# A change to a kernel

A Trainium2 kernel in raw Bass. Each change is traced through the code before it is run; then its result is given, and at the end why.

## The inputs

From the reference program:

~~~python
D_MODEL = 1024
BATCH = 1
SEQ = 512
DEPTH = 2
DEC_BATCH = 8
DEC_SEQ = 8
PAST_LEN = 4096
PAGE_SIZE = 128
POOL_WIDTH = D_MODEL // 2
POOL_WINDOWS = (2, 4, 8, 16)
POOL_GROUPS = len(POOL_WINDOWS)
POOL_GROUP_DIM = POOL_WIDTH // POOL_GROUPS
POOL_BUF = max(POOL_WINDOWS) - 1
RET_WIDTH = D_MODEL - POOL_WIDTH
RET_HEADS = 4
RET_HEAD_DIM = RET_WIDTH // RET_HEADS
RET_CHUNK = 128
ROPE_BASE = 10000.0
IN_WIDTH = POOL_WIDTH + 4 * RET_WIDTH
N_EXPERT_GROUPS = 4
EXPERTS_PER_GROUP = 4
N_EXPERTS = N_EXPERT_GROUPS * EXPERTS_PER_GROUP
EXPERT_TOP_K = 2
D_EXPERT = D_MODEL // 4
RMS_EPS = 1e-6
GN_EPS = 1e-5
kernel_name = "hybrid_pool_retention_hmoe_step"
_drawn_inputs = setup_inputs
def setup_inputs(seed: int = 0) -> dict:
    key = jax.random.key(seed)
    ks = jax.random.split(key, 20)
    f32 = jnp.float32
    nrm = lambda k, s, sc: jax.random.normal(k, s, f32) * sc
    return {
        "x_prompt": nrm(ks[0], (BATCH, SEQ, D_MODEL), 1.0),
        "x_sample": nrm(ks[1], (DEC_BATCH, DEC_SEQ, D_MODEL), 1.0),
        "cache_pool": nrm(ks[2], (DEPTH, DEC_BATCH, POOL_BUF, POOL_WIDTH), 1.0),
        "state_ret": nrm(ks[3], (DEPTH, DEC_BATCH, RET_HEADS, RET_HEAD_DIM, RET_HEAD_DIM), 0.5),
        "norm_mix": 1.0 + nrm(ks[4], (DEPTH, D_MODEL), 0.02),
        "w_in": nrm(ks[5], (DEPTH, D_MODEL, IN_WIDTH), D_MODEL ** -0.5),
        "w_pool": nrm(ks[6], (DEPTH, POOL_GROUPS, POOL_GROUP_DIM, POOL_GROUP_DIM), POOL_GROUP_DIM ** -0.5),
        "pool_scale": 1.0 + nrm(ks[7], (DEPTH, POOL_WIDTH), 0.1),
        "ret_gn": 1.0 + nrm(ks[8], (DEPTH, RET_WIDTH), 0.02),
        "w_out": nrm(ks[9], (DEPTH, D_MODEL, D_MODEL), D_MODEL ** -0.5),
        "norm_ffn": 1.0 + nrm(ks[10], (DEPTH, D_MODEL), 0.02),
        "w_router_group": nrm(ks[11], (DEPTH, D_MODEL, N_EXPERT_GROUPS), D_MODEL ** -0.5),
        "b_router_group": nrm(ks[12], (DEPTH, N_EXPERT_GROUPS), 0.01),
        "w_router_expert": nrm(ks[13], (DEPTH, D_MODEL, N_EXPERTS), D_MODEL ** -0.5),
        "b_router_expert": nrm(ks[14], (DEPTH, N_EXPERTS), 0.01),
        "w_gate": nrm(ks[15], (DEPTH, N_EXPERTS, D_MODEL, D_EXPERT), D_MODEL ** -0.5),
        "w_up": nrm(ks[16], (DEPTH, N_EXPERTS, D_MODEL, D_EXPERT), D_MODEL ** -0.5),
        "w_down": nrm(ks[17], (DEPTH, N_EXPERTS, D_EXPERT, D_MODEL), D_EXPERT ** -0.5),
        "norm_final": 1.0 + nrm(ks[18], (D_MODEL,), 0.02),
    }
def setup_inputs(seed=0):
    import zlib
    import numpy as np
    out = dict(_drawn_inputs(seed))
    spreads = {}
    factors = {'ret_gn': 3.214, 'b_router_group': 2.782, 'b_router_expert': 11.819, 'norm_final': 8.385}
    for name, (base, spread) in spreads.items():
        noise = np.random.default_rng([zlib.crc32(name.encode()), seed]).standard_normal(out[name].shape)
        drawn = base * np.exp(spread * noise) if base else spread * noise
        out[name] = __import__('jax').numpy.asarray(drawn.astype(out[name].dtype))
    for name, factor in factors.items():
        out[name] = (out[name] * factor).astype(out[name].dtype)
    return out
~~~

## The kernel

This version passes the check below. Parts that the changes do not touch are left out, as marked.

~~~python
from contextlib import ExitStack
import numpy as np
import concourse.bass as bass
from concourse import mybir
ALU = mybir.AluOpType
ACT = mybir.ActivationFunctionType
AX = mybir.AxisListType
F32 = mybir.dt.float32
F32R = mybir.dt.float32r
BF16 = mybir.dt.bfloat16
I32 = mybir.dt.int32
U32 = mybir.dt.uint32
P = 128
D = 1024
SEQ, DECB, DECS, PAST = 512, 8, 8, 4096
NL = 2
KC = D // P
NT = 5
LAST = NT - 1
NSAMP = DECB * DECS
TOK = NT * P
PW = 512
NH = 4
# ... lines 24 to 28 left out
UW = 16 + SEQ + DECB * 24
WIN_STEPS, WOUT_STEPS = 5 * KC, 2 * KC
# ... lines 31 to 36 left out
def constant_tables():
# ... lines 38 to 47 left out
    def decay(chunk):
# ... lines 49 to 85 left out
def build(nc, a, o):
# ... lines 87 to 89 left out
    with ctx:
# ... lines 91 to 96 left out
        def tile(name, shape, dt=F32, off=None):
            size = int(np.prod(shape[1:])) * (2 if dt == BF16 else 4)
            return nc.alloc_sbuf_tensor_at(name, shape, dt, offset=place(size) if off is None else off)
# ... lines 100 to 106 left out
        gnrow = tile("gnrow", [P, PW])
        cpn = tile("cpn", [DECB * BUF, PW])
        wr = tile("wr", [P, KC, 20])
        wrh = tile("wrh", [P, KC, 20], F32R)
        wrl = tile("wrl", [P, KC, 20], F32R)
# ... lines 112 to 115 left out
        e0 = place(24 * 1024)
# ... lines 117 to 124 left out
        region = place(40 * 1024)
        hT = tile("hT", [P, KC, TOK], F32R, off=region)
        lT = tile("lT", [P, KC, TOK], F32R, off=region + 20 * 1024)
# ... lines 128 to 134 left out
        pidx = tile("pidx", [P, NT * NE], U32, off=region + 4096 * 9 + 3072)
        tidx = tile("tidx", [P, NT * NE], U32, off=region + 4096 * 9 + 3072 + 320)
        tmpf = tile("tmpf", [P, NT * NE], off=region + 4096 * 9 + 3072 + 640)
        hgT = tile("hgT", [P, KC, P], off=region + 4096 * 6)
        actT = tile("actT", [P, 2, P], off=region + 4096 * 9 + 1024)
        back = [tile(f"back{i}", [P, D], off=shared + 4096 * i) for i in range(2 * NT)]
# ... lines 141 to 152 stand in the diff
            rt[0] += (int(np.prod(shape[1:])) * (2 if dt == BF16 else 4) + 31) // 32 * 32
            assert rt[0] <= r12 + 12 * 1024
# ... lines 155 to 163 left out
        both = [route(f"both{k}", [P, NT, NE]) for k in range(2)]
# ... lines 165 to 177 left out
        bnst = tile("bnst", [P, NH, 6])
        mv = tile("mv", [P, NH, 2])
        gnrt = tile("gnrt", [P, NH])
# ... lines 181 to 187 stand in the diff
        hP = tile("hP", [P, NH, TOK], F32R, off=e0)
        lP = tile("lP", [P, NH, TOK], F32R, off=e0 + 10 * 1024)
        uT = tile("uT", [P, UW])
        dT = tile("dT", [P, TOK])
        edge = tile("edge", [P, 16])
        wa = place(2 * UW * 4)
        winA = tile("winA", [P, UW], off=wa)
# ... lines 195 to 201 stand in the diff
        tab_d = nc.dram_tensor("tab_d", (TOK * NE, 1), U32).ap()
        def sem(name):
# ... lines 204 to 215 stand in the diff
        whi = sem("whi"); wlo = sem("wlo"); wpe = sem("wpe"); zmm = sem("zmm")
        zfree = [sem(f"zfree{i}") for i in range(ZB)]
        xmm = sem("xmm"); xw = sem("xw"); sg_done = sem("sg_done")
        ut_done = sem("ut_done"); uT_done = sem("uT_done"); win_done = sem("win_done"); d_done = sem("d_done")
        yp_done = sem("yp_done"); phi = sem("phi"); plo = sem("plo")
        rope = sem("rope"); kd_done = sem("kd_done"); qk_tr = sem("qk_tr"); qk_ev = sem("qk_ev"); qd_done = sem("qd_done")
        sc_mm = sem("sc_mm"); sc_ev = sem("sc_ev"); o_mm = sem("o_mm"); kv_mm = sem("kv_mm"); s_upd = sem("s_upd")
# ... lines 223 to 229 stand in the diff
        dhi = sem("dhi"); dlo = sem("dlo"); dpe = sem("dpe")
        t_mm = sem("t_mm"); hg_hi = sem("hg_hi"); hg_lo = sem("hg_lo"); silu_done = sem("silu_done")
        act_done = sem("act_done"); at_mm = sem("at_mm"); at_hi = sem("at_hi"); at_lo = sem("at_lo")
        yA = sem("yA"); yV = sem("yV")
# ... lines 234 to 240 stand in the diff
                return v.rearrange("p (a b) -> p a b", a=shape[0])
            if len(shape) == 2:
                return v.rearrange("p (a b c) -> p a b c", a=shape[0], b=shape[1])
            return v
        ident = c("ident")
        OFFS = {"q": 0, "k": 1, "v": 2, "g": 3}
        def zq(t, name):
            return z[:, t, OFFS[name], :]
        def heads(ap):
            return ap.rearrange("p (h d) -> p h d", h=NH)
        def over(ap, n, dim=1):
            v = ap.unsqueeze(dim)
            shape = list(v.shape)
            shape[dim] = n
            return v.to_broadcast(shape)
        ZUSES = [len(range(b, 5 * NT, ZB)) for b in range(ZB)]
        EUSES = [len(range(s, NE, 3)) for s in range(3)]
        def z_there(eng, L, g, t):
            m = 5 * g + t
            eng.wait_ge(zfree[m % ZB], L * ZUSES[m % ZB] + m // ZB + 1)
# ... lines 261 to 264 left out
        def experts(eng, body):
# ... lines 266 to 269 left out
            with eng.Fori(0, (LOOP1 - LOOP0) // 3) as i:
# ... lines 271 to 273 left out
                at(e)
        def first(e):
# ... lines 276 to 281 stand in the diff
            L, s = divmod(S, W_STEPS)
            g, k = divmod(s, KC)
            if k < KC - 1:
                eng.wait_ge(wpe, (W_STEPS * L // KC + g) * (KC - 1) + k + 1)
            elif g < 5:
                eng.wait_ge(zmm, 5 * NT * L + NT * (g + 1))
            else:
                eng.wait_ge(xmm, 2 * NT * L + NT * (g - 4))
        block = ctx.enter_context(nc.Block())
        @block.sync
        def _(sp):
# ... lines 293 to 363 left out
            for L in range(NL):
# ... lines 365 to 400 left out
                for s in range(3):
                    sp.wait_ge(y_sc[s], 16 * EUSES[s] * (L + 1))
# ... lines 403 to 414 stand in the diff
            def link(ins):
                chain[0] += 1
                ins.then_inc(pool_chain, 1)
                pool.wait_ge(pool_chain, chain[0])
# ... lines 419 to 421 left out
            pool.memset(dT[:, SEQ + NSAMP:TOK], 0.0).then_inc(ready0, 1)
            pool.wait_ge(cst_ld, 48)
            def rope_tile(L, t):
                for qk in (0, 1):
                    z_there(pool, L, 1 + qk, t)
                    v = z[:, t, qk, :].rearrange("p (h s d) -> p h s d", h=NH, s=2)
                    cs, sn, ns = (c(n, NT)[:, t, :] for n in ("cos", "sin", "nsin"))
                    cosb = cs.unsqueeze(1).unsqueeze(1).to_broadcast([P, NH, 2, HALF])
                    pool.tensor_tensor(ropA[:, :, :, :], v, cosb, ALU.mult)
                    pool.tensor_tensor(ropB[:, :, 0, :], v[:, :, 1, :], over(ns, NH), ALU.mult)
                    link(pool.tensor_tensor(ropB[:, :, 1, :], v[:, :, 0, :], over(sn, NH), ALU.mult))
                    last = pool.tensor_tensor(v, ropA[:, :, :, :], ropB[:, :, :, :], ALU.add)
                    if qk == 0:
# ... lines 435 to 440 stand in the diff
                                        in_offset=bass.IndirectOffsetOnAxis(ap=tidx[:, e:e + 1], axis=0),
                                        bounds_check=TOK - 1, oob_is_err=False).then_inc(gat[s], 16)
            def scatter(L, e):
# ... lines 444 to 446 left out
                pool.indirect_dma_start(out=y_d, out_offset=bass.IndirectOffsetOnAxis(ap=pidx[:, e:e + 1], axis=0),
                                        in_=y[s][:, :], in_offset=None,
                                        bounds_check=2 * TOK - 1, oob_is_err=False).then_inc(y_sc[s], 16)
# ... lines 450 to 459 stand in the diff
                        pool.wait_ge(d_done, NH * L + g)
                    if g == NH - 1:
                        for t in range(2):
                            rope_tile(L, t)
                    pool.wait_ge(uT_done, 3 * (NH * L + g + 1))
                    src = uT
                    for r in range(g + 1):
                        dst = (winA, winB)[r % 2]
                        n = 1 << r
                        lo = 2 * n - 1
                        pool.tensor_tensor(dst[:, lo:UW], src[:, lo:UW], src[:, lo - n:UW - n], ALU.add).then_inc(win_done, 1)
                        w += 1
# ... lines 472 to 485 stand in the diff
                pool.wait_ge(slots_done, L + 1)
                pool.wait_ge(tab_init, 16 * (L + 1))
                for i in range(2 * NT):
                    pool.indirect_dma_start(out=tab_d, out_offset=bass.IndirectOffsetOnAxis(ap=slot_u[:, i // NT, i % NT:i % NT + 1], axis=0),
                                            in_=ints[:, i:i + 1], in_offset=None,
                                            bounds_check=TOK * NE - 1, oob_is_err=False).then_inc(slot_sc, 16)
# ... lines 492 to 511 left out
                with pool.If(n > P):
# ... lines 513 to 515 left out
                    with pool.Fori(1, NT) as turn:
                        with pool.Fori(0, NE) as e:
# ... lines 518 to 520 left out
                            pool.indirect_dma_start(out=hg[0][:, :], out_offset=None, in_=xn_d,
                                                    in_offset=bass.IndirectOffsetOnAxis(ap=gidx[:, 0:1], axis=0),
                                                    bounds_check=TOK - 1, oob_is_err=False).then_inc(v["g"], 16)
# ... lines 524 to 526 left out
                            pool.indirect_dma_start(out=y_d, out_offset=bass.IndirectOffsetOnAxis(ap=sidx[:, 0:1], axis=0),
                                                    in_=y[0][:, :], in_offset=None,
                                                    bounds_check=2 * TOK - 1, oob_is_err=False).then_inc(v["sc"], 16)
                            pool.wait_ge(v["sc"], 16 * (col - NE + 1))
                with pool.Else():
                    pool.wait_ge(t_mm, NE * (L + 1))
# ... lines 533 to 539 stand in the diff
            def norm_root(n, t):
                if n == 0:
                    sc.wait_ge(x_ld[t], 16)
                    sc.wait_ge(ready0, 5)
# ... lines 544 to 550 stand in the diff
                sc.wait_ge(sq_done, NT * n + t + 1)
                sc.activation(rms[:, t:t + 1], ss[:, t:t + 1], ACT.Sqrt, bias=eps[:, 0:1], scale=1.0 / D).then_inc(rms_done, 1)
            def norm_hi(n, t):
# ... lines 554 to 559 stand in the diff
                    sc.activation(hT[:, 4 * half:4 * half + 4, t * P:(t + 1) * P], tr_bank(n, i).rearrange("p (k c) -> p k c", k=4),
                                  ACT.Copy).then_inc(hi_done, 1)
# ... lines 562 to 576 left out
            def z_evac(L, g, tiles):
                for t in tiles:
                    m = 5 * g + t
                    sc.wait_ge(zmm, 25 * L + m + 1)
                    dst = unat[:, t, :] if g == 0 else z[:, t, g - 1, :]
# ... lines 582 to 619 left out
            def pool_u(L, g):
                if g or L:
                    sc.wait_ge(d_done, NH * L + g)
                sc.wait_ge(ut_done, NH * L + g + 1)
                samp = uT[:, 16 + SEQ:].rearrange("p (b w) -> p b w", b=DECB)
                sc.activation(uT[:, 16:16 + SEQ], ps[6][:, :], ACT.Copy).then_inc(uT_done, 1)
                sc.activation(samp[:, :, 16:24], ps[7][:, 0:NSAMP].rearrange("p (b s) -> p b s", b=DECB), ACT.Copy).then_inc(uT_done, 1)
                sc.activation(samp[:, :, 1:16], ps[7][:, P:P + DECB * BUF].rearrange("p (b s) -> p b s", b=DECB), ACT.Copy).then_inc(uT_done, 1)
            def pool_hi(L, g):
                sc.wait_ge(small_ld, 128 * (L + 1))
# ... lines 630 to 635 stand in the diff
                        w_hi(L, s)
                norm(2 * L)
# ... lines 638 to 662 stand in the diff
                for s in range(WIN_STEPS + SPL, W_STEPS):
# ... lines 664 to 666 left out
                for t in range(2):
                    sc.wait_ge(xn_st[t], 16 * (L + 1))
                sc.wait_ge(gdone, L + 1)
                sc.activation(gex[:, :, :], gd[:, :, :], ACT.Exp).then_inc(gexp, 1)
# ... lines 671 to 695 left out
            for t in range(NT):
# ... lines 697 to 701 left out
                else:
                    sc.dma_start(o["y_sample"].rearrange("b s d -> (b s) d"), xn[0][t][0:NSAMP, :]).then_inc(xn_st[t], 16)
            for t in range(NT):
                sc.wait_ge(xn_st[t], 16 * (NL + 1))
        def pool_mix(pe, L, g):
            pe.wait_ge(d_done, NH * L + g + 1)
            pe.matmul(ps[6][:, :], wpool[:, g, :], dT[:, 0:SEQ], start=True, stop=True)
            pe.matmul(ps[7][:, 0:P], wpool[:, g, :], dT[:, SEQ:TOK], start=True, stop=True).then_inc(yp_done, 1)
        def on_t(pe, L, t):
            pe.wait_ge(on_done, NT * L + t + 1)
# ... lines 712 to 718 stand in the diff
            def transposes(n, t):
# ... lines 720 to 785 left out
            def wout_mm(L, s, t):
# ... lines 787 to 791 left out
                h, l = (hP, lP) if k < NH else (hT, lT)
                last = three(ps[m % 8][:, :], h[:, k, t * P:(t + 1) * P], l[:, k, t * P:(t + 1) * P],
                             wh[S % SPL][:, :], wl[S % SPL][:, :], k == 0, k == KC - 1)
                if k == KC - 1:
# ... lines 796 to 801 stand in the diff
                    if t + 1 < NT:
# ... lines 803 to 806 left out
                for s in range(RAW, WIN_STEPS):
# ... lines 808 to 814 stand in the diff
                            pe.wait_ge(small_ld, 128 * (L + 1))
                            pe.wait_ge(cst_ld, 48)
                        else:
                            pe.wait_ge(plo, 8 * L + 2 * (g - 1))
                        for t in range(LAST):
# ... lines 820 to 893 stand in the diff
                pe.wait_ge(s_new, NH * (L + 1))
                for s in range(2 * KC - SPL):
# ... lines 896 to 946 left out
                pe.wait_ge(yV, NE * (L + 1))
# ... lines 948 to 954 stand in the diff
            v = x[:, t, n * 512:(n + 1) * 512]
            ve.tensor_tensor(v, v, ps[m % 8][:, :], ALU.add).then_inc(xw, 1)
        def routing(ve, L, link, gu_lo):
# ... lines 958 to 1011 left out
        def _(ve):
            chain = [0]
            def link(ins):
                chain[0] += 1
                ins.then_inc(dve_chain, 1)
                ve.wait_ge(dve_chain, chain[0])
            def norm_lo(n, t):
                for half in range(2):
                    i = 2 * t + half
                    ve.wait_ge(hi_done, 10 * n + i + 1)
                    dst = (slice(None), slice(4 * half, 4 * half + 4), slice(t * P, (t + 1) * P))
# ... lines 1023 to 1081 left out
            def pool_d(L, g):
# ... lines 1083 to 1093 left out
                ve.scalar_tensor_tensor(out=dT[:, SEQ:SEQ + NSAMP].rearrange("p (b s) -> p b s", b=DECB), in0=ws, scalar=inv, in1=us,
                                        op0=ALU.mult, op1=ALU.subtract).then_inc(d_done, 1)
            def pool_lo(L, g):
                ve.wait_ge(phi, 8 * L + 2 * g + 1)
                ve.scalar_tensor_tensor(out=lP[:, g, 0:SEQ], in0=ps[6][:, :], scalar=pscale[:, g:g + 1], in1=hP[:, g, 0:SEQ].bitcast(F32),
                                        op0=ALU.mult, op1=ALU.subtract).then_inc(plo, 1)
                ve.wait_ge(phi, 8 * L + 2 * g + 2)
                ve.scalar_tensor_tensor(out=lP[:, g, SEQ:TOK], in0=ps[7][:, 0:P], scalar=pscale[:, g:g + 1], in1=hP[:, g, SEQ:TOK].bitcast(F32),
                                        op0=ALU.mult, op1=ALU.subtract).then_inc(plo, 1)
            def combine(L, t):
# ... lines 1104 to 1114 stand in the diff
                    for s in range(RAW):
                        w_lo(L, s)
                    norm(2 * L, lambda t: combine(L - 1, t))
                else:
                    norm(0)
                    ve.wait_ge(cst_ld, 48)
# ... lines 1121 to 1203 stand in the diff
                    if s == WIN_STEPS + KC + 3:
                        for t in range(NT):
                            x_add(ve, L, 0, t)
                norm(2 * L + 1, lambda t: x_add(ve, L, 1, t))
                routing(ve, L, link, gu_lo)
# ... lines 1209 to 1235 left out
    host.update(cst=cst, tri=tri.astype(ml_dtypes.bfloat16), ints=ints)
# ... lines 1237 to 1243 left out
~~~

## The check

Each version is built for the chip and then run in the instruction-level simulator with its race detector on. The run must end, and the outputs must be finite and agree with the reference within bounds. A version can fail by a data race, a semaphore race, a deadlock, NaN or inf, wrong values, a read of memory that it has not written, or a refusal by the build. The simulator fills memory that was never written with NaN and refuses most reads of bytes that still belong to an earlier tile.

## Change 1, to the kernel above

~~~diff
--- before.py
+++ after.py
@@ -141,12 +141,10 @@
         r12 = place(12 * 1024)
         eh = [tile(f"eh{i}", [P, 2 * PW], F32R, off=wring + 4096 * i if i < 4 else r12 + 4096 * (i - 4)) for i in range(6)]
         unat = tile("unat", [P, NT, PW], off=r12)
-        qT = tile("qT", [P, NH, P], off=r12)
-        kT = tile("kT", [P, NH, P], off=r12 + 2048)
-        qdT = tile("qdT", [P, NH, P], off=r12 + 2048 * 2)
-        scT = tile("scT", [P, NH, P], off=r12 + 2048 * 3)
-        kd = tile("kd", [P, NH, P], off=r12 + 2048 * 4)
-        on = tile("on", [P, NH, P], off=r12 + 2048 * 5)
+        def twice(name, i, at1):
+            return [tile(f"{name}0", [P, NH, P], off=r12 + 2048 * i), tile(f"{name}1", [P, NH, P], off=region + at1)]
+        qT = twice("qT", 0, 8 * 1024)
+        kT, qdT, scT, kd, on = (twice(name, 1 + i, 20 * 1024 + 2048 * i) for i, name in enumerate(("kT", "qdT", "scT", "kd", "on")))
         rt = [r12 + 8192]
         def route(name, shape, dt=F32):
             off = rt[0]
@@ -181,7 +179,7 @@
         gnrs = tile("gnrs", [P, NH])
         eps = tile("eps", [P, 2])
         s0_at = [place(4096) for i in range(2)]
-        s0 = [tile(f"s0{i}", [P, DECB, P], off=s0_at[i]) for i in range(2)]
+        s0 = [tile(f"s0{h}", [P, DECB, P], off=(s0_at + [region, region + 4096])[h]) for h in range(NH)]
         st = tile("st", [P, NH, P])
         xn = [[tile(f"xm{t}", [P, D], off=e0 + 4096 * t) for t in range(NT)],
               [tile(f"xf{t}", [P, D], off=r12 + 4096 * t) for t in range(3)] + [tile(f"xf{3 + i}", [P, D], off=s0_at[i]) for i in range(2)]]
@@ -195,7 +193,7 @@
         winB = tile("winB", [P, UW], off=wa + UW * 4)
         ropA = tile("ropA", [P, NH, 2, HALF], off=wa)
         ropB = tile("ropB", [P, NH, 2, HALF], off=wa + 2048)
-        vb = tile("vb", [P, DECB, P], off=wa)
+        vb = [tile(f"vb{i}", [P, DECB, P], off=(wa, e0 + 20 * 1024)[i]) for i in range(2)]
         ps = [ctx.enter_context(nc.psum_tensor(f"ps{i}", [P, 512], F32)) for i in range(8)]
         xn_d = nc.dram_tensor("xn_d", (TOK, D), F32).ap()
         y_d = nc.dram_tensor("y_d", (2 * TOK, D), F32).ap()
@@ -204,12 +202,12 @@
             return ctx.enter_context(nc.semaphore(name))
         ident_ld = sem("ident_ld"); cst_ld = sem("cst_ld"); x_ld = [sem(f"x_ld{t}") for t in range(NT)]; gain_ld = sem("gain_ld")
         small_ld = sem("small_ld"); raw_ld = [sem(f"raw_ld{i}") for i in range(RAW)]
-        s0_ld = [sem(f"s0_ld{i}") for i in range(2)]; gu_ld = [sem(f"gu_ld{i}") for i in range(3)]
+        s0_ld = [sem(f"s0_ld{h}") for h in range(NH)]; gu_ld = [sem(f"gu_ld{i}") for i in range(3)]
         dn_ld = [sem(f"dn_ld{i}") for i in range(3)]; gat = [sem(f"gat{i}") for i in range(3)]
-        comb_ld = [sem(f"comb_ld{i}") for i in range(2 * NT)]
+        comb_ld = [sem(f"comb_ld{t}") for t in range(NT)]
         tab_init = sem("tab_init"); slot_sc = sem("slot_sc"); idx_ld = sem("idx_ld")
         xn_st = [sem(f"xn_st{t}") for t in range(NT)]; upool_st = sem("upool_st"); st_st = sem("st_st")
-        s0_st = [sem(f"s0_st{i}") for i in range(2)]; y_sc = [sem(f"y_sc{i}") for i in range(3)]
+        s0_st = [sem(f"s0_st{h}") for h in range(NH)]; y_sc = [sem(f"y_sc{i}") for i in range(3)]
         out_st = sem("out_st")
         ready0 = sem("ready0"); sq_done = sem("sq_done"); rms_done = sem("rms_done"); xn_done = sem("xn_done")
         tr_done = sem("tr_done"); hi_done = sem("hi_done"); lo_done = sem("lo_done")
@@ -223,7 +221,7 @@
         st_ready = sem("st_ready"); o_ev = sem("o_ev"); o_back = sem("o_back"); gn_st = sem("gn_st"); gn_rt = sem("gn_rt")
         gn_free = sem("gn_free"); on_done = sem("on_done"); on_tr = sem("on_tr"); ohi = sem("ohi"); olo = sem("olo")
         vb_done = sem("vb_done"); skv_mm = sem("skv_mm"); s_new = sem("s_new")
-        wr_hi = sem("wr_hi"); wr_lo = sem("wr_lo"); lg_mm = sem("lg_mm"); gdone = sem("gdone"); gexp = sem("gexp")
+        wr_lo = sem("wr_lo"); lg_mm = sem("lg_mm"); gdone = sem("gdone"); gexp = sem("gexp")
         dv_done = sem("dv_done"); dvexp = sem("dvexp"); taken_done = sem("taken_done"); pos_mm = sem("pos_mm")
         slots_done = sem("slots_done"); tidx_done = sem("tidx_done"); hg_clear = sem("hg_clear"); most_done = sem("most_done")
         ghi = sem("ghi"); glo = sem("glo"); gpe = sem("gpe")
@@ -234,7 +232,7 @@
         comb = sem("comb")
         ov = [{k: sem(f"ov{L}_{k}") for k in ("ld", "g", "t", "h", "gu", "s", "a", "at", "aT", "d", "y", "sc")}
               for L in range(NL)]
-        dve_chain = sem("dve_chain"); act_chain = sem("act_chain"); pool_chain = sem("pool_chain")
+        dve_chain = sem("dve_chain"); pool_chain = sem("pool_chain")
         def c(name, *shape):
             v = cst[:, at[name][0]:at[name][1]]
             if len(shape) == 1:
@@ -276,6 +274,8 @@
             return isinstance(e, int) and e == 0
         def final(e):
             return isinstance(e, int) and e == NE - 1
+        B_ON, B_Q, B_O, B_KV, B_OT, B_K, B_SC, B_BACK = 0, 1, (2, 3), 4, 5, 6, 7, 3
+        B_SKV = ((4, 2), (1, 6))
         def tr_bank(n, i):
             return ps[(2 if n % 2 else 5) + i % 3][:, :]
         def step_done(eng, S):
@@ -403,12 +403,12 @@
                 for i in range(2 * NT):
                     t, k = divmod(i, 2)
                     n = P if t < LAST else NSAMP
-                    sp.dma_start(back[i][0:n, :], y_d[k * TOK + t * P:k * TOK + t * P + n, :]).then_inc(comb_ld[i], 16)
+                    sp.dma_start(back[i][0:n, :], y_d[k * TOK + t * P:k * TOK + t * P + n, :]).then_inc(comb_ld[t], 16)
             sp.wait_ge(out_st, 16 * NL)
             sp.wait_ge(upool_st, 32 * NL)
             sp.wait_ge(st_st, 16 * NL)
-            for i in range(2):
-                sp.wait_ge(s0_st[i], 32 * NL)
+            for h in range(NH):
+                sp.wait_ge(s0_st[h], 16 * NL)
         @block.gpsimd
         def _(pool):
             chain = [0]
@@ -435,6 +435,15 @@
                         link(last)
                 last.then_inc(rope, 1)
                 pool.wait_ge(rope, NT * L + t + 1)
+            def load_s0(L, h):
+                pool.dma_start(s0[h][:, :, :], a["state_ret"][L, :, h].rearrange("b d e -> d b e")).then_inc(s0_ld[h], 16)
+            def key_decay(L, t):
+                if t >= 2:
+                    pool.wait_ge(kv_mm, LAST * L + t - 1)
+                pool.tensor_tensor(kd[t % 2][:, :, :], heads(zq(t, "k")),
+                                   c("kdec", 2)[:, int(t == LAST), :].unsqueeze(2).to_broadcast([P, NH, P]), ALU.mult).then_inc(kd_done, 1)
+                z_there(pool, L, 4, t)
+                pool.tensor_tensor(z[:, t, 3, :], z[:, t, 3, :], gnrow[:, :], ALU.mult).then_inc(sg_done, 1)
             def gather(e):
                 s = e % 3
                 pool.indirect_dma_start(out=hg[s][:, :], out_offset=None, in_=xn_d,
@@ -450,10 +459,10 @@
             for L in range(NL):
                 pool.dma_start(tab_d.rearrange("(j p e) o -> p j (e o)", j=NT, p=P),
                                ints[:, 2 * NT:].rearrange("p (j e) -> p j e", j=NT)).then_inc(tab_init, 16)
-                for i in range(2):
+                for h in range(2):
                     if L:
-                        pool.wait_ge(xn_st[3 + i], 16 * L)
-                    pool.dma_start(s0[i][:, :, :], a["state_ret"][L, :, i].rearrange("b d e -> d b e")).then_inc(s0_ld[i], 16)
+                        pool.wait_ge(xn_st[3 + h], 16 * L)
+                    load_s0(L, h)
                 w = 0
                 for g in range(NH):
                     if g or L:
@@ -472,14 +481,27 @@
                         pool.wait_ge(win_done, 10 * L + w)
                         src = dst
                 pool.wait_ge(d_done, NH * (L + 1))
-                for t in range(2, NT):
-                    rope_tile(L, t)
+                rope_tile(L, 2)
+                pool.wait_ge(upool_st, 32 * (L + 1))
+                key_decay(L, 0)
+                rope_tile(L, 3)
+                key_decay(L, 1)
+                for h in range(2, NH):
+                    load_s0(L, h)
+                rope_tile(L, 4)
+                for h in range(NH):
+                    if h == 1:
+                        for t in (2, 3):
+                            key_decay(L, t)
+                    if h >= 2:
+                        pool.wait_ge(skv_mm, NH * L + h - 1)
+                    pool.tensor_tensor(vb[h % 2][:, :, :], over(zq(LAST, "v")[:, h * P:(h + 1) * P], DECB),
+                                       c("seqm").unsqueeze(2).to_broadcast([P, DECB, P]), ALU.mult).then_inc(vb_done, 1)
+                    if h == 1:
+                        key_decay(L, LAST)
                 for h in range(NH):
                     pool.wait_ge(s_new, NH * L + h + 1)
-                    pool.dma_start(o["new_ret_sample"][L, :, h].rearrange("b d e -> d b e"), s0[h % 2][:, :, :]).then_inc(s0_st[h % 2], 16)
-                    if h < 2:
-                        pool.wait_ge(s0_st[h % 2], 32 * L + 16)
-                        pool.dma_start(s0[h % 2][:, :, :], a["state_ret"][L, :, h + 2].rearrange("b d e -> d b e")).then_inc(s0_ld[h % 2], 16)
+                    pool.dma_start(o["new_ret_sample"][L, :, h].rearrange("b d e -> d b e"), s0[h][:, :, :]).then_inc(s0_st[h], 16)
                 pool.wait_ge(lg_mm, L + 1)
                 for s in range(3):
                     pool.memset(hg[s][:, :], 0.0).then_inc(hg_clear, 1)
@@ -533,7 +555,7 @@
                 pool.wait_ge(t_mm, NE * (L + 1))
         def o_hi(eng, L, t):
             eng.wait_ge(on_tr, NT * L + t + 1)
-            eng.activation(hT[:, NH:KC, t * P:(t + 1) * P], heads(ps[7][:, :]), ACT.Copy).then_inc(ohi, 1)
+            eng.activation(hT[:, NH:KC, t * P:(t + 1) * P], heads(ps[B_ON][:, :]), ACT.Copy).then_inc(ohi, 1)
         @block.scalar
         def _(sc):
             chain = [0]
@@ -544,7 +566,7 @@
                 elif n % 2:
                     sc.wait_ge(xw, 10 * (n // 2) + NT + t + 1)
                     if t >= 3:
-                        sc.wait_ge(s0_st[t - 3], 16 * (n + 1))
+                        sc.wait_ge(s0_st[t - 3], 8 * (n + 1))
                 else:
                     sc.wait_ge(comb, 10 * (n // 2 - 1) + 2 * (t + 1))
                 sc.activation(xn[n % 2][t][:, :], x[:, t, :], ACT.Square, accum_out=ss[:, t:t + 1]).then_inc(sq_done, 1)
@@ -554,6 +576,9 @@
                 if n % 2:
                     sc.wait_ge(xn_done, NT * n + t + 1)
                     sc.dma_start(xn_d[t * P:(t + 1) * P, :], xn[1][t][:, :]).then_inc(xn_st[t], 16)
+                    if t == 0:
+                        for h in range(2, NH):
+                            sc.wait_ge(s0_st[h], 8 * (n + 1))
                 for half in range(2):
                     i = 2 * t + half
                     sc.wait_ge(tr_done, 10 * n + i + 1)
@@ -630,6 +655,12 @@
                 sc.wait_ge(yp_done, NH * L + g + 1)
                 sc.activation(hP[:, g, 0:SEQ], ps[6][:, :], ACT.Copy, scale=pscale[:, g:g + 1]).then_inc(phi, 1)
                 sc.activation(hP[:, g, SEQ:TOK], ps[7][:, 0:P], ACT.Copy, scale=pscale[:, g:g + 1]).then_inc(phi, 1)
+            def qk_evac(L, t):
+                if t == 0:
+                    sc.wait_ge(upool_st, 32 * (L + 1))
+                sc.wait_ge(qk_tr, NT * L + t + 1)
+                sc.activation(qT[t % 2][:, :, :], heads(ps[B_Q][:, :]), ACT.Copy).then_inc(qk_ev, 1)
+                sc.activation(kT[t % 2][:, :, :], heads(ps[B_K][:, :]), ACT.Copy).then_inc(qk_ev, 1)
             for L in range(NL):
                 if L:
                     for s in range(RAW):
@@ -638,25 +669,26 @@
                 for s in range(RAW, WIN_STEPS + SPL):
                     w_hi(L, s)
                     g, k = divmod(s, KC)
+                    if k == 5 and g:
+                        pool_u(L, g - 1)
                     if k == 2 and g:
+                        if g >= 2:
+                            pool_hi(L, g - 2)
+                        if g == 5:
+                            qk_evac(L, 0)
                         z_evac(L, g - 1, (0, 2, 4) if g < 5 else range(NT))
-                    if k == 6 and g:
-                        pool_u(L, g - 1)
-                    if k == 4 and g >= 2:
-                        pool_hi(L, g - 2)
-                pool_hi(L, NH - 1)
-                sc.wait_ge(upool_st, 32 * (L + 1))
                 for t in range(NT):
-                    sc.wait_ge(qk_tr, NT * L + t + 1)
-                    sc.activation(qT[:, :, :], heads(ps[0][:, :]), ACT.Copy).then_inc(qk_ev, 1)
-                    sc.activation(kT[:, :, :], heads(ps[1][:, :]), ACT.Copy).then_inc(qk_ev, 1)
-                    if t:
-                        o_hi(sc, L, t - 1)
-                    if t == LAST:
+                    if t >= 2:
+                        o_hi(sc, L, t - 2)
+                    if t < LAST:
+                        qk_evac(L, t + 1)
+                    else:
                         sc.wait_ge(st_ready, LAST * (L + 1))
                         sc.dma_start(o["new_ret_prompt"][L, 0].rearrange("h d e -> d h e"), st[:, :, :]).then_inc(st_st, 16)
-                        sc.wait_ge(o_mm, NT * L + NT)
-                        sc.activation(scT[:, :, :], heads(ps[6][:, :]), ACT.Copy).then_inc(o_ev, 1)
+                        o_hi(sc, L, t - 1)
+                        for h in range(2):
+                            sc.wait_ge(o_mm, (NT + 1) * L + LAST + h + 1)
+                            sc.activation(scT[1][:, 2 * h:2 * h + 2, :], heads(ps[B_OT][:, :])[:, 2 * h:2 * h + 2, :], ACT.Copy).then_inc(o_ev, 1)
                     sc.wait_ge(gn_st, NT * L + t + 1)
                     sc.activation(gnrt[:, :], mv[:, :, 1], ACT.Sqrt, bias=eps[:, 1:2], scale=1.0).then_inc(gn_rt, 1)
                 o_hi(sc, L, LAST)
@@ -712,7 +744,7 @@
             if t:
                 pe.wait_ge(olo, NT * L + t)
             for h in range(NH):
-                last = pe.transpose(ps[7][:, h * P:(h + 1) * P], on[:, h, :], ident)
+                last = pe.transpose(ps[B_ON][:, h * P:(h + 1) * P], on[t % 2][:, h, :], ident)
             last.then_inc(on_tr, 1)
         @block.tensor
         def _(pe):
@@ -796,6 +828,23 @@
                     last.then_inc(xmm, 1)
                 elif t == LAST:
                     last.then_inc(wpe, 1)
+            def qk_t(L, t):
+                T = NT * L + t
+                pe.wait_ge(rope, T + 1)
+                if t:
+                    pe.wait_ge(qk_ev, 2 * T)
+                    pe.wait_ge(qd_done, T)
+                for h in range(NH):
+                    pe.transpose(ps[B_Q][:, h * P:(h + 1) * P], zq(t, "q")[:, h * P:(h + 1) * P], ident)
+                for h in range(NH):
+                    last = pe.transpose(ps[B_K][:, h * P:(h + 1) * P], zq(t, "k")[:, h * P:(h + 1) * P], ident)
+                last.then_inc(qk_tr, 1)
+            def back(L, i):
+                pe.wait_ge(o_ev, 2 * L + i + 1)
+                for h in (2 * i, 2 * i + 1):
+                    last = pe.transpose(ps[B_BACK][:, h * P:(h + 1) * P], scT[1][:, h, :], ident)
+                if i:
+                    last.then_inc(o_back, 1)
             for L in range(NL):
                 transposes(2 * L, 0)
                 for t in range(NT):
@@ -808,7 +857,7 @@
                     for t in range(NT):
                         win_mm(L, s, t)
                     g, k = divmod(s, KC)
-                    if g and k == 2:
+                    if g and k == 1:
                         if g == 1:
                             for t in range(NT):
                                 z_there(pe, L, 0, t)
@@ -820,74 +869,71 @@
                             pe.transpose(ps[6][:, t * P:(t + 1) * P], unat[:, t, (g - 1) * P:g * P], ident)
                         pe.transpose(ps[7][:, 0:P], unat[:, LAST, (g - 1) * P:g * P], ident)
                         pe.transpose(ps[7][:, P:P + DECB * BUF], cpn[:, (g - 1) * P:g * P], ident[0:DECB * BUF, 0:DECB * BUF]).then_inc(ut_done, 1)
-                    if g and k == 6:
+                    if g and k == 5:
                         pool_mix(pe, L, g - 1)
-                for g in range(5):
-                    for t in range(NT):
-                        z_there(pe, L, g, t)
-                pe.wait_ge(plo, 8 * (L + 1))
-                pe.wait_ge(uT_done, 12 * (L + 1))
+                    if g == 4 and k == 6:
+                        z_there(pe, L, 3, LAST)
+                        pe.wait_ge(plo, 8 * (L + 1))
+                        qk_t(L, 0)
                 for t in range(NT):
                     T = NT * L + t
-                    pe.wait_ge(rope, T + 1)
-                    if t:
-                        pe.wait_ge(qk_ev, 2 * T)
-                        pe.wait_ge(qd_done, T)
-                    for h in range(NH):
-                        pe.transpose(ps[0][:, h * P:(h + 1) * P], zq(t, "q")[:, h * P:(h + 1) * P], ident)
-                    for h in range(NH):
-                        last = pe.transpose(ps[1][:, h * P:(h + 1) * P], zq(t, "k")[:, h * P:(h + 1) * P], ident)
-                    last.then_inc(qk_tr, 1)
                     pe.wait_ge(qk_ev, 2 * T + 2)
                     if t:
                         pe.wait_ge(sc_ev, T)
                     for h in range(NH):
-                        last = pe.matmul(ps[2][:, h * P:(h + 1) * P], kT[:, h, :], qT[:, h, :], start=True, stop=True)
+                        last = pe.matmul(ps[B_SC][:, h * P:(h + 1) * P], kT[t % 2][:, h, :], qT[t % 2][:, h, :], start=True, stop=True)
                     last.then_inc(sc_mm, 1)
-                    if t:
-                        on_t(pe, L, t - 1)
+                    if t < LAST:
+                        qk_t(L, t + 1)
+                    if t == 0:
+                        for tt in range(NT):
+                            z_there(pe, L, 4, tt)
+                            z_there(pe, L, 3, tt)
                     pe.wait_ge(sc_ev, T + 1)
                     pe.wait_ge(qd_done, T + 1)
-                    for tt in (t,):
-                        z_there(pe, L, 3, tt)
                     if t < LAST:
+                        if t >= 2:
+                            pe.wait_ge(gn_free, T - 1)
                         if t:
-                            pe.wait_ge(gn_free, T)
                             pe.wait_ge(st_ready, 4 * L + t)
                         for h in range(NH):
-                            out = ps[3][:, h * P:(h + 1) * P]
-                            last = pe.matmul(out, scT[:, h, :], zq(t, "v")[:, h * P:(h + 1) * P], start=True, stop=(t == 0))
+                            out = ps[B_O[t % 2]][:, h * P:(h + 1) * P]
+                            last = pe.matmul(out, scT[t % 2][:, h, :], zq(t, "v")[:, h * P:(h + 1) * P], start=True, stop=(t == 0))
                             if t:
-                                last = pe.matmul(out, qdT[:, h, :], st[:, h, :], start=False, stop=True)
+                                last = pe.matmul(out, qdT[t % 2][:, h, :], st[:, h, :], start=False, stop=True)
                         last.then_inc(o_mm, 1)
                         pe.wait_ge(kd_done, T + 1)
                         for h in range(NH):
-                            last = pe.matmul(ps[4][:, h * P:(h + 1) * P], kd[:, h, :], zq(t, "v")[:, h * P:(h + 1) * P], start=True, stop=True)
+                            last = pe.matmul(ps[B_KV][:, h * P:(h + 1) * P], kd[t % 2][:, h, :], zq(t, "v")[:, h * P:(h + 1) * P], start=True, stop=True)
                         last.then_inc(kv_mm, 1)
+                        if t:
+                            on_t(pe, L, t - 1)
                     else:
                         for h in range(NH):
-                            out = ps[6][:, h * P:(h + 1) * P]
-                            pe.wait_ge(s0_ld[h % 2], 16 * (2 * L + h // 2 + 1))
-                            pe.matmul(out, zq(t, "v")[:, h * P:(h + 1) * P], scT[:, h, :], start=True, stop=False)
+                            out = ps[B_OT][:, h * P:(h + 1) * P]
+                            pe.wait_ge(s0_ld[h], 16 * (L + 1))
+                            pe.matmul(out, zq(t, "v")[:, h * P:(h + 1) * P], scT[0][:, h, :], start=True, stop=False)
                             for b in range(DECB):
-                                last = pe.matmul(out[:, b * DECS:(b + 1) * DECS], s0[h % 2][:, b, :], qdT[:, h, b * DECS:(b + 1) * DECS],
+                                last = pe.matmul(out[:, b * DECS:(b + 1) * DECS], s0[h][:, b, :], qdT[0][:, h, b * DECS:(b + 1) * DECS],
                                                  start=False, stop=(b == DECB - 1))
-                            if h == NH - 1:
+                            if h % 2:
                                 last.then_inc(o_mm, 1)
                             pe.wait_ge(vb_done, NH * L + h + 1)
-                            if h:
-                                pe.wait_ge(s_new, NH * L + h)
-                            else:
+                            if h >= 2:
+                                pe.wait_ge(s_new, NH * L + h - 1)
+                            elif h == 0:
                                 pe.wait_ge(st_ready, 4 * L + 4)
                                 pe.wait_ge(kd_done, T + 1)
+                                pe.wait_ge(gn_free, T - 1)
                             for n in range(2):
-                                last = pe.matmul(ps[4 + n][:, :], kd[:, h, :], vb[:, 4 * n:4 * n + 4, :], start=True, stop=True)
+                                last = pe.matmul(ps[B_SKV[h % 2][n]][:, :], kd[0][:, h, :], vb[h % 2][:, 4 * n:4 * n + 4, :], start=True, stop=True)
                             last.then_inc(skv_mm, 1)
-                        pe.wait_ge(o_ev, L + 1)
-                        pe.wait_ge(gn_free, T)
-                        for h in range(NH):
-                            last = pe.transpose(ps[3][:, h * P:(h + 1) * P], scT[:, h, :], ident)
-                        last.then_inc(o_back, 1)
+                            if h == 0:
+                                on_t(pe, L, t - 1)
+                            if h == 2:
+                                pe.wait_ge(gn_free, T)
+                                back(L, 0)
+                        back(L, 1)
                 on_t(pe, L, LAST)
                 pe.wait_ge(phi, 8 * (L + 1))
                 pe.wait_ge(olo, NT * (L + 1))
@@ -948,7 +994,7 @@
         def o_lo(ve, L, t):
             ve.wait_ge(ohi, NT * L + t + 1)
             dst = (slice(None), slice(NH, KC), slice(t * P, (t + 1) * P))
-            ve.tensor_tensor(lT[dst], heads(ps[7][:, :]), hT[dst].bitcast(F32), ALU.subtract).then_inc(olo, 1)
+            ve.tensor_tensor(lT[dst], heads(ps[B_ON][:, :]), hT[dst].bitcast(F32), ALU.subtract).then_inc(olo, 1)
         def x_add(ve, L, n, t):
             m = 5 * n + t
             ve.wait_ge(xmm, 10 * L + m + 1)
@@ -1104,11 +1150,39 @@
                 for k in range(2):
                     i = 2 * t + k
                     n = P if t < LAST else NSAMP
-                    ve.wait_ge(comb_ld[i], 16 * (L + 1))
+                    if k == 0:
+                        ve.wait_ge(comb_ld[t], 32 * (L + 1))
                     if k:
                         ve.wait_ge(comb, 10 * L + 2 * t + 1)
                     ve.scalar_tensor_tensor(out=x[0:n, t, :], in0=back[i][0:n, :], scalar=pgate[0:n, k, t:t + 1], in1=x[0:n, t, :],
                                             op0=ALU.mult, op1=ALU.add).then_inc(comb, 1)
+            def q_decay(L, t):
+                T = NT * L + t
+                ve.wait_ge(qk_ev, 2 * T + 1)
+                ve.tensor_tensor(qdT[t % 2][:, :, :], heads(ps[B_Q][:, :]), c("qdec", 2, NH)[:, int(t == LAST), :, :], ALU.mult).then_inc(qd_done, 1)
+            def o_bank(t):
+                return ps[B_O[t % 2] if t < LAST else B_BACK]
+            def group_stats(L, t):
+                if t < LAST:
+                    ve.wait_ge(o_mm, (NT + 1) * L + t + 1)
+                for h in range(NH):
+                    last = ve.bn_stats(bnst[:, h, :], o_bank(t)[:, h * P:(h + 1) * P])
+                link(last)
+                for h in range(NH):
+                    last = ve.bn_aggr(mv[:, h, :], bnst[:, h, :])
+                last.then_inc(gn_st, 1)
+            def group_norm(L, t):
+                T = NT * L + t
+                ve.wait_ge(gn_rt, T + 1)
+                link(ve.reciprocal(gnrs[:, :], gnrt[:, :]))
+                if t >= 2:
+                    ve.wait_ge(on_tr, T - 1)
+                for h in range(NH):
+                    last = ve.tensor_scalar(on[t % 2][:, h, :], o_bank(t)[:, h * P:(h + 1) * P], mv[:, h, 0:1], gnrs[:, h:h + 1], ALU.subtract, ALU.mult)
+                last.then_inc(gn_free, 1)
+                ve.wait_ge(gn_free, T + 1)
+                ve.wait_ge(sg_done, T + 1)
+                ve.tensor_tensor(on[t % 2][:, :, :], on[t % 2][:, :, :], heads(zq(t, "g")), ALU.mult).then_inc(on_done, 1)
             ve.wait_ge(ready0, 5)
             for L in range(NL):
                 if L:
@@ -1121,83 +1195,56 @@
                 for s in range(RAW, WIN_STEPS + SPL):
                     w_lo(L, s)
                     g, k = divmod(s, KC)
+                    if k == 2 and g >= 2:
+                        pool_lo(L, g - 2)
+                    if s == WIN_STEPS + 2:
+                        ve.wait_ge(upool_st, 32 * (L + 1))
+                        q_decay(L, 0)
                     if k == 2 and 0 < g < 5:
                         for t in (1, 3):
                             m = 5 * (g - 1) + t
                             ve.wait_ge(zmm, 25 * L + m + 1)
                             dst = unat[:, t, :] if g == 1 else z[:, t, g - 2, :]
                             ve.tensor_copy(dst, ps[m % ZB][:, :]).then_inc(zfree[m % ZB], 1)
-                    if k == 1 and g >= 2:
+                    if k == 0 and g >= 2:
                         pool_d(L, g - 2)
-                    if k == 4 and g >= 2:
-                        pool_lo(L, g - 2)
-                pool_lo(L, NH - 1)
-                ve.wait_ge(small_ld, 128 * (L + 1))
-                link(ve.tensor_copy(wrh[:, :, :], wr[:, :, :]))
-                ve.tensor_tensor(wrl[:, :, :], wr[:, :, :], wrh[:, :, :].bitcast(F32), ALU.subtract).then_inc(wr_lo, 1)
-                for t in range(NT):
-                    z_there(ve, L, 4, t)
-                    last = ve.tensor_tensor(z[:, t, 3, :], z[:, t, 3, :], gnrow[:, :], ALU.mult)
-                last.then_inc(sg_done, 1)
-                ve.wait_ge(sg_done, L + 1)
-                ve.wait_ge(upool_st, 32 * (L + 1))
                 for t in range(NT):
                     T = NT * L + t
-                    kind = 1 if t == LAST else 0
-                    ve.wait_ge(rope, T + 1)
-                    if 1 <= t:
-                        ve.wait_ge(kv_mm, 4 * L + t)
-                    ve.tensor_tensor(kd[:, :, :], heads(zq(t, "k")), c("kdec", 2)[:, kind, :].unsqueeze(2).to_broadcast([P, NH, P]),
-                                     ALU.mult).then_inc(kd_done, 1)
-                    ve.wait_ge(qk_ev, 2 * T + 1)
+                    kind = int(t == LAST)
+                    ve.wait_ge(sc_mm, T + 1)
+                    ve.tensor_tensor(scT[t % 2][:, :, :], heads(ps[B_SC][:, :]), c("decay", 2, NH)[:, kind, :, :], ALU.mult).then_inc(sc_ev, 1)
                     if t:
-                        ve.wait_ge(o_mm, T)
-                    ve.tensor_tensor(qdT[:, :, :], heads(ps[0][:, :]), c("qdec", 2, NH)[:, kind, :, :], ALU.mult).then_inc(qd_done, 1)
-                    if t:
-                        o_lo(ve, L, t - 1)
-                    ve.wait_ge(sc_mm, T + 1)
-                    ve.tensor_tensor(scT[:, :, :], heads(ps[2][:, :]), c("decay", 2, NH)[:, kind, :, :], ALU.mult).then_inc(sc_ev, 1)
+                        group_norm(L, t - 1)
+                    if t >= 2:
+                        o_lo(ve, L, t - 2)
                     if t < LAST:
+                        q_decay(L, t + 1)
+                        group_stats(L, t)
                         ve.wait_ge(kv_mm, 4 * L + t + 1)
                         if t == 0 and L:
                             ve.wait_ge(st_st, 16 * L)
                         for h in range(NH):
                             if t == 0:
-                                last = ve.tensor_copy(st[:, h, :], ps[4][:, h * P:(h + 1) * P])
+                                last = ve.tensor_copy(st[:, h, :], ps[B_KV][:, h * P:(h + 1) * P])
                             else:
                                 last = ve.scalar_tensor_tensor(out=st[:, h, :], in0=st[:, h, :], scalar=float(chunk_decay[0][h]),
-                                                               in1=ps[4][:, h * P:(h + 1) * P], op0=ALU.mult, op1=ALU.add)
+                                                               in1=ps[B_KV][:, h * P:(h + 1) * P], op0=ALU.mult, op1=ALU.add)
                         last.then_inc(st_ready, 1)
                         ve.wait_ge(st_ready, 4 * L + t + 1)
                     else:
+                        o_lo(ve, L, t - 1)
                         for h in range(NH):
-                            if h:
-                                ve.wait_ge(skv_mm, NH * L + h)
-                            ve.tensor_tensor(vb[:, :, :], over(zq(t, "v")[:, h * P:(h + 1) * P], DECB),
-                                             c("seqm").unsqueeze(2).to_broadcast([P, DECB, P]), ALU.mult).then_inc(vb_done, 1)
                             ve.wait_ge(skv_mm, NH * L + h + 1)
                             for n in range(2):
-                                v = s0[h % 2][:, 4 * n:4 * n + 4, :]
+                                v = s0[h][:, 4 * n:4 * n + 4, :]
                                 last = ve.scalar_tensor_tensor(out=v, in0=v, scalar=float(chunk_decay[1][h]),
-                                                               in1=ps[4 + n][:, :].rearrange("p (b e) -> p b e", b=4), op0=ALU.mult, op1=ALU.add)
+                                                               in1=ps[B_SKV[h % 2][n]][:, :].rearrange("p (b e) -> p b e", b=4), op0=ALU.mult, op1=ALU.add)
                             last.then_inc(s_new, 1)
                         ve.wait_ge(o_back, L + 1)
-                    ve.wait_ge(o_mm, T + 1)
-                    for h in range(NH):
-                        last = ve.bn_stats(bnst[:, h, :], ps[3][:, h * P:(h + 1) * P])
-                    link(last)
-                    for h in range(NH):
-                        last = ve.bn_aggr(mv[:, h, :], bnst[:, h, :])
-                    last.then_inc(gn_st, 1)
-                    ve.wait_ge(gn_rt, T + 1)
-                    link(ve.reciprocal(gnrs[:, :], gnrt[:, :]))
-                    if t:
-                        ve.wait_ge(on_tr, T)
-                    for h in range(NH):
-                        last = ve.tensor_scalar(on[:, h, :], ps[3][:, h * P:(h + 1) * P], mv[:, h, 0:1], gnrs[:, h:h + 1], ALU.subtract, ALU.mult)
-                    last.then_inc(gn_free, 1)
-                    ve.wait_ge(gn_free, T + 1)
-                    ve.tensor_tensor(on[:, :, :], on[:, :, :], heads(zq(t, "g")), ALU.mult).then_inc(on_done, 1)
+                        group_stats(L, t)
+                        group_norm(L, t)
+                        link(ve.tensor_copy(wrh[:, :, :], wr[:, :, :]))
+                        ve.tensor_tensor(wrl[:, :, :], wr[:, :, :], wrh[:, :, :].bitcast(F32), ALU.subtract).then_inc(wr_lo, 1)
                 o_lo(ve, L, LAST)
                 for s in range(WIN_STEPS + SPL, W_STEPS):
                     w_lo(L, s)
~~~

### Trace

1. The hunks in order.
- `qT,kT,qdT,scT,kd,on` are doubled. The second copies sit at `region+8K` and `region+20K..30K`.
- `s0` grows to four tiles, the new two at `region` and `region+4096`.
- `vb` is doubled, the second at `e0+20K`.
- `s0_ld` and `s0_st` become per head, `comb_ld` per tile. `wr_hi` and `act_chain` are dropped.
- Bank names: ON 0, Q 1, O (2,3), KV 4, OT 5, K 6, SC 7, BACK 3, SKV ((4,2),(1,6)).
- SP: new `comb_ld[t]` and final `s0_st` counts.
- Pool takes over `kd`, the gate scaling and `vb`, and loads `s0[2..3]` early.
- ACT: `o_hi` reads bank 0, new `s0_st` waits, `qk_evac`, shifted step hooks, `ps[B_OT]` evacuated in two halves.
- PE: `qk_t`, `back`, shifted hooks, retention loop pipelined, two `o_mm` increments at `LAST`.
- DVE: `q_decay`, `group_stats`, `group_norm`, shifted hooks, `wrh/wrl` moved.

2. Aliases in `region`. One `k` slice of `hT` is 640·4 = 2560 B, so k=0..3 cover bytes 0..10240. `s0[2]` (0..4096), `s0[3]` (4096..8192) and `qT1` (8192..10240) lie inside. The five 2 KiB tiles cover 20480..30720, exactly `lT` k=0..3. `wout_mm` takes `(hP, lP) if k < NH`, so these slices are dead once the input projection has passed k=3 of g=4.
- `load_s0(L,2)` and `kd[1]` come after `z_there(pool, L, 4, 0)`, which implies `zmm` at k=7 of g=4. The Trainium skill (TensorE: Matmul & The Clock Gate) states that matmuls end in program order, so the k≤3 reads are complete.
- `norm_hi` rewrites `hT` only after `s0_st[h] >= 8*(n+1)`: 16 at n=1, 32 at n=3, one store per layer. The counts agree.
- `vb[1]` begins where `lP` and `xn[0]` end, at `e0+20K`. The other `e0` tiles are left out.

3. Dropped names. Any use of `act_chain` or `wr_hi` would lie in lines left out. No printed line uses them.

4. Early `qk_t(L,0)` at g=4, k=6 writes banks 1 and 6 while group 4 is still accumulating. Does it hit a live bank? `ZB` is left out. The guard `z_there(pe, L, 3, LAST)` is m=19, which maps to bank 1 for ZB=6. Group 4 (m=20..24) then uses banks 2,3,4,5,0 and bank 1 is free. Bank 6 and the score bank 7 are released by `plo >= 8*(L+1)`.

5. Deadlock around that `plo` wait? `pool_lo(L,3)` runs at s=42 after `w_lo(42)`, while PE stands after step 38.
- `SPL` is left out. The old code called `pool_hi(L, NH-1)` after the loop, so s=44 was never reached and SPL ≤ 4. The four 4 KiB `eh` tiles in `wring` fit SPL=4, where slot 42 reuses step 38's slot, already issued.
- ACT at s=42 runs `pool_hi(3)` (needs `yp_done` from s=37), then `qk_evac(0)`, then `z_evac(4)`. `qk_tr` needs `rope` 1, given in Pool's g=3 trip. No cycle appears.

6. Pool counts, L=0. `key_decay(2)` waits `kv_mm>=1`, (3) waits 2 and (4) waits 3, each the previous reader of the same `kd` copy. `kd[0]` lies over `unat` and follows `upool_st`. `vb[0]` lies over `ropA/ropB` and follows the `rope` self-wait. For h=2,3 the wait `skv_mm >= h-1` frees `vb[h%2]`. `gnrow` is ordered by `small_ld → phi → pool_lo → d_done`. `sg_done` now counts five per layer, matching `T+1` in `group_norm`.

7. Prompt tiles t=0..3.
- `scT[t%2]` is rewritten after `sc_mm>=T+1`, which follows tile t-2's output matmuls on PE.
- `qT`, `kT` and `qdT` for t+1 follow `qk_tr`, issued after tile t-1's readers.
- Bank 1 is read by ACT and then by DVE after `qk_ev>=2T+1`, while ACT moves to bank 6.
- O banks: `gn_free>=T-1` is `group_norm(t-2)`.
- Bank 4: `st_ready>=4L+t`. Bank 0: `olo>=NT*L+t` in `on_t`.
- At t=2 DVE needs `gn_rt` 2, `ohi` 1 and `qk_ev` 7. ACT gives these in the order `gn_rt` (trip 1), `o_hi(0)`, `qk_evac(3)`, which is consistent.
- `o_mm` counts 4+2 = 6 per layer, matching `(NT+1)*L+t+1`.

8. Sample tile, SKV banks. Bank 4 follows `st_ready` 4, and bank 2 follows `gn_free>=T-1` = 3 (norm of tile 2). Bank 1 follows `qd_done` 5 and bank 6 follows `qk_ev` 10. Heads 2,3 wait `s_new>=h-1`. `back(L,0)` writes bank 3 after `gn_free>=T` = 4 and `o_ev` 1. All are ordered.

9. Sample tile, bank 5. Is ACT's first half-copy kept apart from PE's later heads? The PE sequence for L=0:
- h=0 writes columns 0..127.
- h=1 writes 128..255, and `if h % 2: last.then_inc(o_mm, 1)` gives `o_mm`=5. Then `vb_done>=2` and two SKV matmuls into banks 1 and 6.
- h=2 waits only `pe.wait_ge(s0_ld[h], 16 * (L + 1))`, met long before, and issues nine matmuls into `ps[5]` columns 256..383 on all 128 partitions.

ACT meanwhile passes `sc.wait_ge(o_mm, (NT + 1) * L + LAST + h + 1)` = 5 and reads `heads(ps[B_OT])[:, 0:2, :]`, columns 0..255 of the same bank. Its signal `o_ev` is first waited on in `back(L,0)`, called under `if h == 2` after those nine matmuls. No wait passed before them (`vb_done`, `on_done`, `olo`, `s0_ld`) derives from that copy. In the other direction ACT's wait value 5 is met before h=2 starts.

So a TensorE write and a ScalarE read of bank 5 have no order. The Trainium skill (PSUM — Partial Sum Buffer) states that two engines on the same bank and quadrant collide even at disjoint columns, and that guarding must be by bank rather than by address. The old code read the bank only after `h == NH - 1`. Head 3 is safe, since `back(L,0)` has waited `o_ev` by then, and the second copy waits `o_mm`=6.

10. Remaining places. `comb_ld[t]` is shared by two DMAs, but the wait is the full `32*(L+1)`, so both have landed. `s0_st[t-3] >= 8*(n+1)` before `xn[1][3..4]` matches one store per layer. The dropped `small_ld` wait before `wrh` is covered by `phi` in `pool_lo`. Pool's new operands (`z`, `cst`, `gnrow`, `kd`, `vb`) are all in SBUF. PE's `back` function is local to the tensor block, so SP and DVE still see the tile list.

11. Weighing. The aliases, counts and wait cycles close on printed lines, given ZB=6 and SPL=4 as the guards imply. The one open fault is step 9: head 2's matmuls into bank 5 against ACT's read of heads 0–1. The missing order holds on every schedule and is met in layer 0. The bytes are disjoint, so a purely address-based check would let it through. A PSUM bank conflict counts as a data race here, so the forecast is a data race on `ps[B_OT]`.

Verdict before the run: it fails with a data race (chance of passing: 27 in 100).

### Result

The version failed with a data race.

~~~text
PsumBankConflict: PSUM bank conflict (core 0): Activation READ(ps5) and the earlier PE WRITE(ps5) both use PSUM bank 5, partitions 0-31, and nothing orders them: the earlier instruction is PE instruction #821 and engine Activation is only synchronized with PE instructions through #812.
Prior Instruction I-4249 :  PE Matmult out=[dt.float32@ps5_set+296:[[512, 128], [1, 8]]] in=[dt.float32@qdT0_125_set+296:[[512, 128], [1, 8]], dt.float32@s02_164_set+640:[[1024, 128], [1, 128]]] start_tensor_calc=False stop_tensor_calc=False tile_size=(128, 128) tile_position=(0, 0) 
Current Instruction I-1855 : ACT Activation wait:S[o_mm]>=5 out=[dt.float32@scT1_128_set:[[512, 128], [1, 256]]] in=[dt.float32@ps5_set:[[512, 128], [1, 256]], 0, 1, 0] func=ActivationFunctionType.Copy  update:S[o_ev]++1
~~~

## Trying a fix

Step 9 found this fault: `ps5_set+296` is head 2, sample 5 (256 + 40), PE #821; `o_mm` 5 covers PE only through #812. A repair must hold head 2 until ACT's first `o_ev`; the same wait inside `back(L, 0)` comes too late.

~~~diff
--- before.py
+++ after.py
@@ -912,4 +912,6 @@
                         for h in range(NH):
                             out = ps[B_OT][:, h * P:(h + 1) * P]
+                            if h == 2:
+                                pe.wait_ge(o_ev, 2 * L + 1)
                             pe.wait_ge(s0_ld[h], 16 * (L + 1))
                             pe.matmul(out, zq(t, "v")[:, h * P:(h + 1) * P], scT[0][:, h, :], start=True, stop=False)
~~~

Head 2 now enters bank 5 only after ACT's first copy; head 3 follows, and the second copy waits for `o_mm` 6. Before that first copy ACT needs `st_ready` 4, `on_tr` 4 and `o_mm` 5, all reached without head 2, so no cycle forms. The count 2 * L + 1 fits two increments per layer. The remaining risk is a later fault in layer 1 or among aliases in left-out lines. Chance of passing: 80 in 100.

The patched version passed the check.

The run confirms step 9's pair as the fault and shows no second one; the patched version was not run on a chip. The patch cures the fault: head 2 enters bank 5 after ACT's first copy, at the price of the overlap between the two. The equal wait in `back(L, 0)` is now redundant. Holding head 2 was not the only possible repair, as "must" above has it: heads 2 and 3 could instead have gone to bank 7, already released by `pe.wait_ge(sc_ev, T + 1)`, with ACT's second copy reading that bank.

## Why change 1 failed

The rule comes from the Trainium skill (PSUM — Partial Sum Buffer): two engines must be ordered per bank and quadrant, even on disjoint columns. Before the change, the increment under `if h == NH - 1` released ACT only after the last head's matmuls into the output's bank (then bank 6), so PE wrote nothing more to it before its own wait on `o_ev`.

A chip would be harmed when the two accesses overlap (not run): that page reports `PSUM_COLLISION`, status 1004, and mostly wrong data for the reader.

The trace in hindsight. Step 9 decided it, naming the pair in the message.

Step 11's doubt about "a purely address-based check" is settled: the message objects by bank, although the columns are disjoint.

Steps 4 and 5 rested on inferred values (`ZB` = 6, `SPL` = 4). Step 3 and the `e0+20K` remark in step 2 rested on left-out lines. The patched version leaves those places unchanged and passes, so the check finds no fault there, but the two values remain unprinted.

To carry over. When a PSUM evacuation is split so that it starts after part of the matmuls, check whether the remaining matmuls write the same bank and quadrant before any wait on that copy. Disjoint columns do not separate them.
